# A change to a kernel

A Trainium2 kernel in raw Bass. Each change is traced through the code before it is run; then its result is given, and at the end why.

## The inputs

From the reference program:

~~~python
D_MODEL = 1024
BATCH = 1
SEQ = 256
DEPTH = 2
CTX_LEN = 256
GRID_W = 64
N_EVEN = (DEPTH + 1) // 2
N_ODD = DEPTH // 2
EPS = 1e-6
NEG_INF = -1e30
ATT_HEADS = 8
ATT_KV_HEADS = 2
ATT_GROUP = ATT_HEADS // ATT_KV_HEADS
ATT_HEAD_DIM = 64
WINDOW = 128
ATT_BLOCK = 128
ROPE_BASE = 10000.0
DN_HEADS = 8
DN_HEAD_DIM = 64
DN_WIDTH = DN_HEADS * DN_HEAD_DIM
DN_CONV = 5
DN_CHUNK = 64
HYB_SPLITS = (ATT_HEADS * ATT_HEAD_DIM, ATT_KV_HEADS * ATT_HEAD_DIM, ATT_KV_HEADS * ATT_HEAD_DIM,
              3 * DN_WIDTH, DN_WIDTH, 2 * DN_HEADS, 2 * DN_HEADS)
HYB_IN = sum(HYB_SPLITS)
HYB_MIX = ATT_HEADS * ATT_HEAD_DIM + DN_WIDTH
SSM_D_INNER = 2 * D_MODEL
SSM_HEAD_DIM = 64
SSM_HEADS = SSM_D_INNER // SSM_HEAD_DIM
SSM_GROUPS = 4
SSM_STATE = 128
SSM_CONV = 5
SSM_CHUNK = 128
SSM_CONV_DIM = SSM_D_INNER + 2 * SSM_GROUPS * SSM_STATE
SSM_SPLITS = (SSM_D_INNER, SSM_CONV_DIM, 2 * SSM_HEADS)
SSM_IN = sum(SSM_SPLITS)
FFN_DIM = 2816
FFN_CONV = 3
f32 = jnp.float32
~~~

The reference program's inputs, by name, type and shape:

~~~text
x: float32 [1, 256, 1024]
c: float32 [1, 1024]
ctx: float32 [1, 256, 1024]
c_ctx: float32 [1024]
mod_w: float32 [2, 1024, 6144]
mod_b: float32 [2, 6144]
norm_mix_g: float32 [2, 1024]
norm_ffn_g: float32 [2, 1024]
ffn_up: float32 [2, 1024, 5632]
ffn_conv: float32 [2, 3, 5632]
ffn_down: float32 [2, 2816, 1024]
hyb_w_in: float32 [1, 1024, 2848]
hyb_w_out: float32 [1, 1024, 1024]
att_sink: float32 [1, 8]
dn_conv: float32 [1, 5, 1536]
dn_a_log: float32 [1, 2, 8]
dn_dt_bias: float32 [1, 2, 8]
dn_norm_g: float32 [1, 64]
ssm_w_in: float32 [1, 1024, 5184]
ssm_conv: float32 [1, 5, 3072]
ssm_a_log: float32 [1, 2, 32]
ssm_dt_bias: float32 [1, 2, 32]
ssm_d: float32 [1, 32]
ssm_norm_g: float32 [1, 2048]
ssm_w_out: float32 [1, 2048, 1024]
final_g: float32 [1024]
~~~

## The kernel

This version passes the check below. Parts that the changes do not touch are left out, as marked.

~~~python
from contextlib import ExitStack
import numpy as np
import concourse.bass as bass
from concourse import mybir
ALU = mybir.AluOpType
ACT = mybir.ActivationFunctionType
AXX = mybir.AxisListType.X
F32 = mybir.dt.float32
F32R = mybir.dt.float32r
P = 128
D = 1024
KD = D // P
LC = 256
LL = 256
T = LC + LL
# ... lines 16 to 18 left out
AH, AKV, HD = 8, 2, 64
# ... lines 20 to 29 left out
SH = SI // 64
# ... lines 31 to 46 left out
COL = {}
# ... lines 48 to 50 left out
        COL[_name] = _at
# ... lines 52 to 79 left out
        for par in range(2):
# ... lines 81 to 85 left out
    step = np.ones((P, T))
    step[:, ::SC] = 0.0
    last, first = np.zeros((P, P)), np.zeros((P, P))
# ... lines 89 to 96 left out
        self.sem, self.base = sem, 0
    def at(self, n):
        return self.base + n
    def end(self, n):
        self.base += n
# ... lines 102 to 106 left out
        self.sem, self.base = sem, base
    def at(self, n):
        return self.base + n
def take(tallies, counts):
    return tuple(t.take(n) for t, n in zip(tallies, counts))
class Chain:
    def __init__(self, sem):
        self.sem, self.n = sem, 0
    def link(self, eng, ins):
        self.n += 1
        ins.then_inc(self.sem, 1)
        eng.wait_ge(self.sem, self.n)
class Stream:
    def __init__(self, raw, landed):
        self.raw, self.landed = raw, landed
        self.plan, self.need, self.total, self.issued = [], [], [0, 0], 0
        self.kinds = {"split": 0, "mod": 0, "extra": 0}
    def add(self, kind, parts):
        g = len(self.plan)
        self.plan.append((kind, self.kinds[kind], parts))
        self.kinds[kind] += 1
        self.total[g % 2] += 16 * len(parts)
        self.need.append(self.total[g % 2])
        return g
class Core:
    pass
def hyb_loads(k, w):
    r = w.rearrange("(k p) n -> p k n", p=P)
    s = k.stream
    first = None
    for a in range(2):
        parts = []
        for j in range(2):
            for par in range(2):
                c0 = (4 * par + 2 * a + j) * HD
                parts.append(((j * P + par * HD, HD), r[:, :, c0:c0 + HD]))
        g = s.add("split", parts)
        first = g if first is None else first
    s.add("split", [((0, 2 * P), r[:, :, AH * HD:AH * HD + 2 * P])])
    s.add("split", [((0, 32), r[:, :, C_BA:C_BA + 32]), ((32, 16), r[:, :, C_BA + 16:C_BA + 32])])
    for c0 in (C_DQKV + DNW, C_DQKV, C_DQKV + 2 * DNW, C_DZ):
# ... lines 148 to 150 left out
def col_loads(k, w, c0, c1, width=2 * P):
# ... lines 152 to 155 left out
def pair_loads(k, w, mod=None, g0=0, first=()):
    r = w.rearrange("(k p) n -> p k n", p=P)
    slots = []
    for c in range(KF):
# ... lines 160 to 164 left out
        if mod is not None and 2 <= c < 18:
            g, h = divmod(c - 2, 2)
            half = mod.rearrange("(h k p) n -> h p k n", k=4, p=P)[h]
# ... lines 168 to 177 left out
def att_row_loads(k, w, extra):
    slots = []
    for half in (1, 0):
        parts = []
        for par in range(2):
            rows = w[4 * par * HD:(4 * par + 4) * HD, half * 512:half * 512 + 512]
# ... lines 184 to 196 left out
def issue_loads(k, sp, upto):
    s = k.stream
    upto = min(upto, len(s.plan))
    while s.issued < upto:
        g = s.issued
        kind, n, parts = s.plan[g]
        if g >= 2:
            was, m, _ = s.plan[g - 2]
            if was == "split":
# ... lines 206 to 213 stand in the diff
            if part[0] in ("rows", "rows4"):
                dst = s.raw[:, g % 2, :].rearrange("p (k n) -> p k n", k=4 if part[0] == "rows4" else 2)
                if part[1] is not None:
                    dst = dst[part[1] * HD:part[1] * HD + HD]
                src = part[2]
            else:
                (c0, w), src = part
                dst = s.raw[:, g % 2, :].rearrange("p (k n) -> p k n", k=KD)[:, :, c0:c0 + w]
            sp.dma_start(dst, src).then_inc(s.landed[g % 2], 16)
        s.issued += 1
def await_load(k, eng, g):
    eng.wait_ge(k.stream.landed[g % 2], k.stream.need[g])
def split_hi(k, act, g, width=None):
    n = k.stream.plan[g][1]
    await_load(k, act, g)
    if n >= 2:
# ... lines 230 to 235 stand in the diff
    dve.wait_ge(k.hi_done.sem, n + 1)
    raw, hi = view(k, k.stream.raw[:, g % 2, :], width), view(k, k.whi[:, n % 2, :], width)
    lo = view(k, k.wlo[:, n % 2, :], width)
    dve.tensor_tensor(lo, raw, hi.bitcast(F32), ALU.subtract).then_inc(k.lo_done.sem, 1)
def split_hi_quarter(k, act, g, i):
    n = k.stream.plan[g][1]
    w = slice(i * KD * P // 2, i * KD * P // 2 + KD * P // 2)
    if i == 0:
        await_load(k, act, g)
        act.wait_ge(k.w_used.sem, n - 1)
    ins = act.activation(k.whi[:, n % 2, w], k.stream.raw[:, g % 2, w], ACT.Copy)
    if i == 3:
        ins.then_inc(k.hi_done.sem, 1)
def split_lo_quarter(k, dve, g, i):
# ... lines 250 to 254 left out
    ins = dve.tensor_tensor(k.wlo[:, n % 2, w], k.stream.raw[:, g % 2, w], k.whi[:, n % 2, w].bitcast(F32), ALU.subtract)
    if i == 3:
        ins.then_inc(k.lo_done.sem, 1)
def split_lo_half(k, dve, g, h):
    n = k.stream.plan[g][1]
    w = slice(h * KD * P, h * KD * P + KD * P)
    if h == 0:
        await_load(k, dve, g)
        dve.wait_ge(k.hi_done.sem, n + 1)
    ins = dve.tensor_tensor(k.wlo[:, n % 2, w], k.stream.raw[:, g % 2, w], k.whi[:, n % 2, w].bitcast(F32), ALU.subtract)
    if h == 1:
        ins.then_inc(k.lo_done.sem, 1)
def extra_hi(k, act, g):
    await_load(k, act, g)
    act.activation(k.xhi[:, k.stream.plan[g][1] % 2, :], k.stream.raw[:, g % 2, :], ACT.Copy).then_inc(k.x_hi_done.sem, 1)
# ... lines 270 to 288 stand in the diff
    else:
# ... lines 290 to 322 stand in the diff
            c = COL["norm_ffn_g" if which else "norm_mix_g"] + layer * KD
# ... lines 324 to 330 stand in the diff
            "norm_mix_g": a["norm_mix_g"], "norm_ffn_g": a["norm_ffn_g"], "final_g": a["final_g"],
            "mod_b0": a["mod_b"][0], "mod_b1": a["mod_b"][1],
# ... lines 333 to 336 left out
                x = x.rearrange("a b ... -> (a b) ...") if len(x.shape) > 2 else x.rearrange("a b -> (a b)")
            return x.rearrange("(r n) -> r n", n=P)
# ... lines 339 to 346 stand in the diff
        mm_done = k.tallies["gemm"][0]
        NX = KD + len(ROWS)
# ... lines 349 to 354 stand in the diff
            return xnorm[:, c, :]
        def load_mod(eng, g):
            for half in range(2):
                r = a["mod_w"][0].rearrange("(h k p) n -> h p k n", k=4, p=P)[half]
                eng.dma_start(k.mod_early[g][:, 4 * half:4 * half + 4, :], r[:, :, g * 512:g * 512 + 512]).then_inc(k.mod_in[g], 16)
        @block.sync
        def _(sp):
# ... lines 362 to 369 stand in the diff
            pool.memset(k.condpad[:, :, :], 0.0).then_inc(k.s_set, 1)
# ... lines 371 to 379 stand in the diff
            act.dma_start(crow[0:8, :], flat(a["c_ctx"])).then_inc(k.s_early, 16)
            act.dma_start(crow[8:16, :], flat(a["c"])).then_inc(k.s_early, 16)
            n = 0
            for t, parts in enumerate(ROWS):
                at = 0
                for name, cnt in parts:
                    if name.startswith("ffn_conv"):
                        r0 = {"a": 0, "b": P, "c": 2 * P}[name[-1]]
                        act.dma_start(rows[at:at + cnt, t, :], ffn_rows[r0:r0 + cnt, :]).then_inc(k.s_rows, 16)
                    elif name == "dn_norm_g":
                        for half in range(2):
                            act.dma_start(rows[at:at + 1, t, half * HD:half * HD + HD], a["dn_norm_g"]).then_inc(k.s_rows, 16)
# ... lines 392 to 397 left out
            act.dma_start(k.sinkrow[0:1, 0:AH], a["att_sink"]).then_inc(k.s_rows, 16)
            act.dma_start(k.sinkrow[0:1, AH:AH + SH], a["ssm_d"]).then_inc(k.s_rows, 16)
            act.dma_start(k.dncol[32:48, 0:1], column(a["dn_a_log"][0])).then_inc(k.s_rows, 16)
            act.dma_start(k.dncol[32:48, 1:2], column(a["dn_dt_bias"][0])).then_inc(k.s_rows, 16)
            act.dma_start(k.smcol[0:2 * SH, 0:1], column(a["ssm_a_log"][0])).then_inc(k.s_rows, 16)
            act.dma_start(k.smcol[0:2 * SH, 1:2], column(a["ssm_dt_bias"][0])).then_inc(k.s_rows, 16)
            assert n + 6 == k.n_rows
            act.wait_ge(k.s_turn.sem, k.s_turn.at(1))
            act.wait_ge(k.s_set, 1)
            act.activation(k.condpad[:, :, 14:16].rearrange("p k s -> p s k"),
                           k.pb[6][:, 0:16].rearrange("p (s k) -> p s k", s=2), ACT.Silu).then_inc(k.s_cond, 1)
# ... lines 409 to 442 stand in the diff
                for t in range(T // P):
                    mm = pe.transpose(x_bank(c)[:, t * P:t * P + P], xtok[:, t, c * P:c * P + P], k.ident)
# ... lines 445 to 536 stand in the diff
        mm = pe.matmul(out, wh, xh, start=(start and n == 0), stop=False)
        if frees is not None and n == 0:
            mm.then_inc(frees, 1)
        pe.matmul(out, wh, xl, start=False, stop=False)
        mm = pe.matmul(out, wl, xh, start=False, stop=(stop and n == last))
    return mm
def conv_taps(k, dve, acc, bank, w, taps, n_seg):
    half = taps // 2
# ... lines 545 to 547 left out
    for n, j in enumerate(order):
# ... lines 549 to 551 left out
        ins = dve.scalar_tensor_tensor(out=ao, in0=bo, scalar=w(j), in1=ao, op0=ALU.mult, op1=ALU.add)
# ... lines 553 to 557 left out
    for par in range(2):
        one = k.ident[0:n, 2 * c + par:2 * c + par + 1]
        mm = pe.matmul(out[par * HD:par * HD + HD, :], bc(one, [n, HD]), rows, start=True, stop=True)
# ... lines 561 to 563 left out
def stage_hyb_attention(k, a, d, g0, hT, lT, qkvT, zT, gt, attq, cath, catl):
# ... lines 565 to 567 left out
    with ExitStack() as st:
        def sb(name, shape, dt=F32):
            return st.enter_context(nc.sbuf_tensor(name, shape, dt))
# ... lines 571 to 583 left out
        step = rt[:, :, :].rearrange("p a n -> p (a n)")[0:16, :]
        mm_done, seed_done, out_done, silu_done = k.tallies["gemm"]
        sq_done, ss_done, se_done, gate_done, scan_done, step_done, col_done, cc_done, dd_done, ex_done = k.tallies["dp"]
# ... lines 587 to 706 left out
            def sums(n):
                pe.wait_ge(bs_done.sem, bs_done.at(n + 1))
                for c in range(4):
                    pe.wait_ge(sq_done.sem, sq_done.at(4 * n + c + 1))
                    mm = pe.matmul(B_BANK[0:16, :], d.rowsum[:, 4 * (1 - n) + c, :], zT[:, c, :], start=(c == 0), stop=(c == 3))
                mm.then_inc(ss_done.sem, 1)
# ... lines 713 to 959 left out
    for t, cnt in zip(k.tallies["gemm"], (NC, 12, NC, 12)):
        t.end(cnt)
    for t, cnt in zip(k.tallies["dp"], (8, 2, 2, 3, 2, 2, 1, 1, 1, 2)):
        t.end(cnt)
    for t, cnt in zip(k.tallies["att"], (48, 1, 5, 5, 1, 1, 2 * NP, NP, 2 * NP, NT, NT, NT, NT, NT, NT, NT, 2 * NP, 2 * NP, NP, NT, NT, NT)):
# ... lines 965 to 970 left out
    def __init__(self, k, layer, gate, g, n_slots, pairs_of, t0, up=None, opens=False, ynorm=None, parts=1):
        self.k, self.layer, self.gate, self.g, self.n_slots, self.pairs_of, self.t0 = k, layer, gate, g, n_slots, pairs_of, t0
# ... lines 973 to 977 left out
        self.norm = None
# ... lines 979 to 982 left out
    def pe(self, pe, after=None, first=0):
# ... lines 984 to 1056 left out
        ns = self.k.stream.plan[self.g[s]][1]
        return ns, *(w[:, ns % 2, :].rearrange("p (k n) -> p k n", k=n) for w in (self.k.whi, self.k.wlo))
    def att(self, pe, m, c, frees=None):
        _, wh, wl = self.weights(0 if m >= 4 else 1, 4)
# ... lines 1061 to 1064 left out
        _, wh, wl = self.weights(2, 2)
# ... lines 1066 to 1096 left out
        self.pe(pe, after, first=3)
class Squares:
    def __init__(self, k, row, sq, acc, sq_done, acc_done):
        self.k, self.row, self.sq, self.acc, self.sq_done, self.acc_done = k, row, sq, acc, sq_done, acc_done
# ... lines 1101 to 1110 left out
        first = self.sq[:, 0, :] if j == 1 else self.acc[:, :]
# ... lines 1112 to 1119 left out
        self.k, self.layer, self.which, self.row, self.slots = k, layer, which, row, slots
        self.t0, self.n = row.t0, row.n
        self.hT, self.lT, self.xn, self.r = hT, lT, b.xn, b.r
# ... lines 1123 to 1137 left out
        k, rows = self.k, 32 * self.nt
# ... lines 1139 to 1142 left out
        rows = 32 * self.nt
# ... lines 1144 to 1146 left out
        k, rows = self.k, 32 * self.nt
# ... lines 1148 to 1185 left out
        wh = k.ahead_hi[:, :].rearrange("p (k n) -> p k n", k=KD)
        wl = k.ahead_lo[:, :].rearrange("p (k n) -> p k n", k=KD)
# ... lines 1188 to 1214 left out
class PartNorm:
    def __init__(self, k, layer, which, row, hT, lT, b, slots):
        self.k, self.layer, self.which, self.row, self.b, self.slots = k, layer, which, row, b, slots
        self.n, self.wide, self.hT, self.lT = row.n, row.wide, hT, lT
        self.nt = self.wide // P
        row.norm = self
# ... lines 1221 to 1233 left out
    def xn(self, n):
        return self.b.pxn[:, n % 4, 0:self.wide]
    def tmp(self, m):
        return self.b.ptmp[:, m, 0:self.wide]
    def act_carry(self, act, m):
        row = self.row
        act.wait_ge(row.out_done.sem, row.out_done.at(m + 1))
        act.activation(self.tmp(m), row.bank(m)[:, row.cols(1)], ACT.Copy,
                       scale=self.k.mod[:, row.layer, row.gate * KD + m, self.seg(1):self.seg(1) + 1]).then_inc(self.tmp_done.sem, 1)
# ... lines 1243 to 1255 left out
    def pool_add(self, pool, p, j):
# ... lines 1257 to 1259 left out
        first = self.sq(KD * p) if j == 1 else self.acc(p)
# ... lines 1261 to 1275 left out
    def act_root(self, act, p):
        k, rows = self.k, 32 * self.nt
        act.wait_ge(self.sum_done.sem, self.sum_done.at(p + 1))
        act.activation(self.b.pr[0:rows, p, :], k.pb[ROW_BANKS[0]][0:rows, 0:P], ACT.Sqrt, bias=k.eps[0:rows, 0:1],
                       scale=1.0 / D).then_inc(self.root_done.sem, 1)
# ... lines 1281 to 1284 left out
    def rstd(self, p):
        return self.k.pb[ROW_BANKS[1 + p]]
    def pe_spread(self, pe, p):
        k, rows, out_done = self.k, 32 * self.nt, self.row.out_done
# ... lines 1289 to 1303 left out
    def act_hi(self, act, n):
# ... lines 1305 to 1307 left out
        act.activation(self.part(self.hT, p, c), self.xn(n), ACT.Identity,
                       bias=k.mod[:, self.layer, 3 * self.which * KD + c, s:s + 1]).then_inc(self.hi_done.sem, 1)
    def dve_lo(self, dve, n):
        k, (p, c) = self.k, divmod(n, KD)
        s = self.seg(p)
        dve.wait_ge(self.hi_done.sem, self.hi_done.at(n + 1))
        dve.scalar_tensor_tensor(out=self.part(self.lT, p, c), in0=self.xn(n), scalar=k.mod[:, self.layer, 3 * self.which * KD + c, s:s + 1],
                                 in1=self.part(self.hT, p, c).bitcast(F32), op0=ALU.add, op1=ALU.subtract).then_inc(self.lo_done.sem, 1)
# ... lines 1316 to 1319 left out
            self.pe_spread(pe, 0)
    def pe_first_slots(self, pe, mm_done):
# ... lines 1322 to 1329 stand in the diff
                for i in range(4):
                    if p == 0 and kk == 0:
                        pe.wait_ge(row.out_done.sem, row.out_done.at(KD + 5 + i))
                    (wh, wl), m = weights[i // 2], i % 2
                    mm = split_matmuls(pe, k.pb[COL_BANKS[i]][:, row.cols(p)],
# ... lines 1335 to 1383 left out
class FfnUp:
    def __init__(self, k, layer, slots, after, norm, gh, gl, acc, mods=None, paired=False):
        self.mods, self.paired = mods, paired
        self.slots = slots + [after]
        self.k, self.layer, self.norm, self.gh, self.gl, self.acc = k, layer, norm, gh, gl, acc
# ... lines 1389 to 1400 left out
        at = COL["ffn_conv"] + self.layer * 6 * KF + (i // 2) + (i % 2) * KF
        return lambda j: self.k.par[:, at + 2 * KF * j:at + 2 * KF * j + 1]
    def pe(self, pe):
        k, hT, lT = self.k, self.norm.hT, self.norm.lT
# ... lines 1405 to 1426 left out
        k, acc = self.k, self.acc
# ... lines 1428 to 1452 left out
        k, acc = self.k, self.acc
# ... lines 1454 to 1479 left out
        sq_done, acc_done, self.sum_done, self.root_done, self.recip_done, _ = take(k.tallies["norm"], (KD, 5, 1, 1, 1, 0))
# ... lines 1481 to 1546 left out
        k.vchain.link(dve, dve.scalar_tensor_tensor(out=p, in0=p, scalar=1.0 / c, in1=e, op0=ALU.add, op1=ALU.mult))
def log1p_end(k, dve, s, p):
    k.vchain.link(dve, dve.scalar_tensor_tensor(out=p, in0=p, scalar=1.0, in1=s, op0=ALU.add, op1=ALU.mult))
# ... lines 1550 to 1554 left out
    def sb(name, shape):
        return st.enter_context(k.nc.sbuf_tensor(name, shape, F32, side="right"))
    d.rows = gt
    d.n_kc, d.n_sums = 15 * DNC, 16 + 8 * 16
    d.sums = sb("dn_selectors", [P, d.n_sums])
# ... lines 1560 to 1567 left out
    def sb(name, shape, dt=F32):
        return st.enter_context(nc.sbuf_tensor(name, shape, dt))
# ... lines 1570 to 1579 left out
def stage_delta_solve(k, d, qkvT, zT, of, ob, hi, lo, row, upto):
# ... lines 1581 to 1596 left out
    with ExitStack() as st:
        def sb(name, shape):
            return st.enter_context(nc.sbuf_tensor(name, shape, F32))
        dec = sb("decay", [P, 8, DNC])
        AT, Tm, Om, Xm = d.AT, d.Tm, d.Om, d.Xm
        S = sb("dn_state", [P, 2, 8, DNC])
# ... lines 1603 to 1618 left out
        def at(j):
            return AT[:, j % 4, :, :]
# ... lines 1621 to 1649 left out
        def _(pe):
# ... lines 1651 to 1740 left out
            for pi in range(NP):
                for lv in range(LV):
# ... lines 1743 to 1751 left out
                            mm = pe.matmul(XY(l)[q, r * DNC:r * DNC + DNC], Om[q, l, r, :], Tm[q, (2 * pi + l) % 4, r, :], start=True, stop=True)
                        mm.then_inc(x_done.sem, 1)
# ... lines 1754 to 1760 stand in the diff
                        pe.wait_ge(xc_done.sem, xc_done.at(e + 1))
                        if e < 2:
# ... lines 1763 to 1795 left out
                                o.pe_spread(pe, 1)
            blocks = [(m, c) for m in range(4, KD) for c in range(4)]
# ... lines 1798 to 1804 stand in the diff
                    if c == 0 and m < 7:
                        pe.wait_ge(fl_done.sem, fl_done.at(m - 3))
                    elif c == 0:
                        pe.wait_ge(k.lo_done.sem, k.stream.plan[row.g[0]][1] + 1)
                    row.att(pe, m, c)
        @block.scalar
        def _(act):
# ... lines 1812 to 1837 left out
            for pi in range(NP):
                for lv in range(LV):
                    it = pi * LV + lv
                    for l in range(2):
                        e = event(pi, lv, l)
# ... lines 1843 to 1849 stand in the diff
                            out(s)
# ... lines 1851 to 1864 left out
                    else:
# ... lines 1866 to 1868 left out
                        if lv == 1:
# ... lines 1870 to 1876 stand in the diff
            act.wait_ge(ks_done.sem, ks_done.at(7))
            split_hi(k, act, row.g[1])
            out(7)
        @block.gpsimd
        def _(pool):
# ... lines 1882 to 1888 left out
            def queries(j):
# ... lines 1890 to 1892 left out
                for dr in range(2):
                    ins = pool.tensor_tensor(gt[:, dr, :, :], gt[:, dr, :, :], qkvT[:, place(0):place(4), n * DNC:n * DNC + DNC], ALU.mult)
# ... lines 1895 to 1915 left out
        def _(dve):
# ... lines 1917 to 1944 left out
            def values(j):
                n = ORDER[j]
                dve.wait_ge(kc_done.sem, kc_done.at(j + 1))
                norm = bc(d.nk[:, n, :].rearrange("p (r o) -> p r o", o=1), [P, 4, DNC])
                dve.tensor_tensor(d.kvtok[:, n, 1, :, :], v8(kv_bank(j)[:, :])[:, 4:8, :], norm, ALU.mult).then_inc(vc_done.sem, 1)
            def residue(s):
# ... lines 1951 to 1954 left out
                for dr, n in ((0, s), (1, mirror(s))):
                    v = d.kvtok[:, n, 1, :, :]
                    rr = rho[:, 4 * dr:4 * dr + 4, :]
                    ins = dve.tensor_tensor(rr, v, rr, ALU.subtract) if s > 0 else dve.tensor_copy(rr, v)
# ... lines 1959 to 1989 left out
            for pi in range(NP):
                more = pi < NP - 1
# ... lines 1992 to 1998 stand in the diff
                        dve.wait_ge(y_done.sem, y_done.at(e + 1))
                        if lv < LV - 1:
                            dve.tensor_tensor(Tm[:, (2 * pi + l) % 4, :, :], Tm[:, (2 * pi + l) % 4, :, :], v8(XY(l)[:, :]), ALU.subtract)
                        dve.tensor_tensor(d.TT[:, un, :, :], d.TT[:, un, :, :], v8(YT(l)[:, :]), ALU.subtract).then_inc(up_done.sem, 1)
# ... lines 2003 to 2030 left out
            ns = k.stream.plan[row.g[0]][1]
            raw, wh, wl = (x.rearrange("p (k m n) -> p k m n", k=4, m=4) for x in (k.stream.raw[:, row.g[0] % 2, :], k.whi[:, ns % 2, :], k.wlo[:, ns % 2, :]))
# ... lines 2033 to 2049 left out
            dve.wait_ge(zs_done.sem, zs_done.at(1))
            o.dve_gate(dve)
# ... lines 2052 to 2058 stand in the diff
        t.end(cnt)
    for t, cnt in zip(k.tallies["ds"], (NCH - 1, NCH, NCH, NCH, NCH - 1, NCH - 1, NCH, NCH, NCH - 2, 3)):
        t.end(cnt)
class DeltaOut:
    def __init__(self, k, d, of, ob, zT, hi, lo, seg, sq, rs, y, banks):
        w = slice(seg * LC, seg * LC + LC)
        self.k, self.d, self.w = k, d, w
        self.of, self.ob, self.z, self.hi, self.lo = (x[:, :, w] for x in (of, ob, zT, hi, lo))
        self.q = d.rows[0:16, 1, w]
        self.sq, self.rs, self.y = sq, rs, y
# ... lines 2069 to 2100 left out
    def dve_scale(self, dve, half):
        k = self.k
        ng = k.par[:, COL["dn_norm_g"]:COL["dn_norm_g"] + 1]
# ... lines 2104 to 2124 left out
        self.k, self.g, self.norm, self.b, self.consts = k, g, norm, b, a["k_ssm"]
# ... lines 2126 to 2160 left out
        k, b, hT, lT = self.k, self.b, self.norm.hT, self.norm.lT
# ... lines 2162 to 2225 left out
        k, b, chunks, acc = self.k, self.b, self.chunks, self.b.acc
# ... lines 2227 to 2285 left out
        k, b, acc = self.k, self.b, self.b.acc
# ... lines 2287 to 2365 left out
        self.step = kc[:, 4 * P:4 * P + T]
# ... lines 2367 to 2391 left out
        k, dtf, H2, step = self.k, self.dtf, self.H2, self.step
# ... lines 2393 to 2455 left out
        self.k, self.b, self.S, self.first, self.ynorm = k, b, S, first, ynorm
# ... lines 2457 to 2460 left out
        self.ident, self.neg, self.quad = b.cr[:, 0:P], b.cr[:, P:3 * P].rearrange("p (d n) -> p d n", d=2), b.cr[:, 3 * P:3 * P + 16]
# ... lines 2462 to 2473 left out
        D, E, Y, S, v4, over = self.D, self.E, self.Y, self.S, self.v4, self.over
        ident, neg, quad = self.ident, self.neg, self.quad
# ... lines 2476 to 2504 left out
        def sums(q):
            pe.wait_ge(self.sq_done.sem, self.sq_done.at(q + 1))
            if q == 6:
                pe.wait_ge(self.ynorm.root_done.sem, self.ynorm.root_done.at(1))
            g = q // 2
            for c in range(2):
                for h in range(2):
                    at, w = 32 * (2 * (g % 2) + h), slice(g // 2 * P, g // 2 * P + P)
                    mm = pe.matmul(k.pb[7][at:at + 32, w], k.ones[:, 0:32], b.sqy[:, q % 2, c * LL + h * P:c * LL + h * P + P],
                                   start=(q % 2 == 0 and c == 0), stop=(q % 2 == 1 and c == 1))
            mm.then_inc(self.sum_done.sem, 1)
# ... lines 2516 to 2527 left out
        D, E, Y, S, v4, over = self.D, self.E, self.Y, self.S, self.v4, self.over
# ... lines 2529 to 2564 left out
        D, E, Y, S, v4, over = self.D, self.E, self.Y, self.S, self.v4, self.over
# ... lines 2566 to 2579 left out
        D, E, Y, S, v4, over = self.D, self.E, self.Y, self.S, self.v4, self.over
# ... lines 2581 to 2718 left out
        norm = Norm(k, 1, 1, row1, h[0], h[1], b, g_up)
# ... lines 2720 to 2804 left out
def build_program(nc, a, out, until=None, dump=None):
    k = Core()
    k.nc = nc
    with ExitStack() as ctx:
        def sb(name, shape, dt=F32, stack=ctx):
            return stack.enter_context(nc.sbuf_tensor(name, shape, dt))
        def sem(name):
            return ctx.enter_context(nc.semaphore(name))
        k.xT = sb("xT", [P, KD, T])
        k.base = sb("base_consts", [P, 2 * P + 16])
        k.ident = k.base[:, 0:P]
        k.pick = k.base[:, 2 * P:2 * P + 16]
        k.par = sb("params", [P, len(ROWS) * P])
        k.mod = sb("mod", [P, 2, 48, 2])
        k.gain = sb("mod_gain", [P, 2, 2, KD, 2])
        k.condpad = ctx.enter_context(nc.sbuf_tensor("cond_padded", [P, KD, 46], F32, side="right"))
        k.modrow = ctx.enter_context(nc.sbuf_tensor("mod_partial_sums", [P, 512], F32, side="right"))
        k.ones = sb("ones", [P, P])
        k.one1 = sb("one_column", [P, 1])
        k.eps = sb("eps", [P, 1])
        k.scratch = sb("scratch", [P, 1])
        k.bcast = sb("head_params", [P, AH + SH])
        k.sinkrow = sb("head_param_row", [1, AH + SH])
        k.dncol = sb("dn_gate_cols", [48, 4])
        k.smcol = sb("ssm_gate_cols", [2 * SH, 4])
        raw = sb("w_raw", [P, 2, KD * 2 * P])
        k.pb = [ctx.enter_context(nc.psum_tensor(f"bank{i}", [P, 512], F32)) for i in range(8)]
        k.stream = Stream(raw, [sem(f"w_landed{i}") for i in range(2)])
        k.hi_done, k.lo_done, k.w_used, k.mod_used = (Tally(sem(n)) for n in ("w_hi", "w_lo", "w_used", "mod_used"))
# ... lines 2834 to 2861 left out
        g_sout, _ = row_loads(k, a["ssm_w_out"][0], SI // P // 2)
        k.ahead = up_parts(up1, 0)
        g_up1 = pair_loads(k, a["ffn_up"][1], first=(None,))
        g_down1, _ = row_loads(k, a["ffn_down"][1], KF // 2)
# ... lines 2866 to 2876 left out
        def put(name, kb, shape, dt=F32):
            return nc.alloc_sbuf_tensor_at(name, shape, dt, offset=base + int(kb * 1024))
        cath, catl = put("cat_att_hi", 0, [P, 4, T], F32R), put("cat_att_lo", 8, [P, 4, T], F32R)
        ctx.enter_context(nc.sbuf_tensor("cat_att_place", [P, 4096], F32))
# ... lines 2881 to 2883 left out
        d.kc = put("dn_consts", 64, [P, d.n_kc])
        with ExitStack() as l0:
            qkvT = sb("dn_qkv", [P, 12, T], stack=l0)
            with ExitStack() as st:
                attq = sb("att_qkv", [P, 6, T], stack=st)
                hT, lT = acts(st, "h0", KD, T)
                ring(st, "hyb")
                k.mod_early = [put(f"mod_early{g}", 16 * g, [P, KD, 512]) for g in range(3)] + [put("mod_early3", 68, [P, KD, 512])]
# ... lines 2892 to 2898 stand in the diff
                stage_hyb_attention(k, a, d, g_hyb, hT, lT, qkvT, zT, gt, attq, cath, catl)
# ... lines 2900 to 2973 left out
~~~

## The check

Each version is built for the chip and then run in the instruction-level simulator with its race detector on. The run must end, and the outputs must be finite and agree with the reference within bounds. A version can fail by a data race, a semaphore race, a deadlock, NaN or inf, wrong values, a read of memory that it has not written, or a refusal by the build. The simulator fills memory that was never written with NaN and refuses most reads of bytes that still belong to an earlier tile. The race detector takes semaphore waits and drains, with what follows from them, as order. Queue order serves between TensorE's matmuls and transposes, except in the row-tile case below; on another engine it does not order a compute instruction's write after an earlier compute instruction's read, whatever the distance. It also counts as data races, when nothing orders them, two engines on one PSUM bank and 32-partition quadrant, reads included; two matmuls from different row tiles of one tiling mode into one bank and quadrant; and two Pool instructions in which different Q7 cores both read or both write the same 16 partitions, the cores being counted from each operand's start partition. A wait on an engine's compute instruction covers its earlier compute instructions. Most reads of SBUF or PSUM bytes last written under another tensor's name are refused, padding included.

## Change 1, to the kernel above

~~~diff
--- before.py
+++ after.py
@@ -206,8 +206,8 @@
                 sp.wait_ge(k.hi_done.sem, m + 1)
                 sp.wait_ge(k.lo_done.sem, m + 1)
             elif was == "extra":
-                sp.wait_ge(k.x_hi_done.sem, m + 1)
-                sp.wait_ge(k.x_lo_done.sem, m + 1)
+                sp.wait_ge(k.x_hi_done.sem, k.x_hi_done.at(m + 1))
+                sp.wait_ge(k.x_lo_done.sem, k.x_lo_done.at(m + 1))
             else:
                 sp.wait_ge(k.mod_used.sem, m + 1)
         for part in parts:
@@ -230,6 +230,23 @@
         act.wait_ge(k.w_used.sem, n - 1)
     raw, hi = view(k, k.stream.raw[:, g % 2, :], width), view(k, k.whi[:, n % 2, :], width)
     act.activation(hi, raw, ACT.Copy).then_inc(k.hi_done.sem, 1)
+def first_hi(k, act, g, h):
+    n = k.stream.plan[g][1]
+    w = slice(h * KD * P, h * KD * P + KD * P)
+    if h == 0:
+        await_load(k, act, g)
+    ins = act.activation(k.whi[:, n % 2, w], k.stream.raw[:, g % 2, w], ACT.Copy)
+    ins.then_inc(k.x_hi_done.sem if h == 0 else k.hi_done.sem, 1)
+def first_lo(k, dve, g, h):
+    n = k.stream.plan[g][1]
+    w = slice(h * KD * P, h * KD * P + KD * P)
+    if h == 0:
+        await_load(k, dve, g)
+        dve.wait_ge(k.x_hi_done.sem, k.x_hi_done.at(1))
+    else:
+        dve.wait_ge(k.hi_done.sem, n + 1)
+    ins = dve.tensor_tensor(k.wlo[:, n % 2, w], k.stream.raw[:, g % 2, w], k.whi[:, n % 2, w].bitcast(F32), ALU.subtract)
+    ins.then_inc(k.x_lo_done.sem if h == 0 else k.lo_done.sem, 1)
 def split_lo(k, dve, g, width=None):
     n = k.stream.plan[g][1]
     await_load(k, dve, g)
@@ -270,19 +287,19 @@
 def extra_lo(k, dve, g):
     await_load(k, dve, g)
     e = k.stream.plan[g][1]
-    dve.wait_ge(k.x_hi_done.sem, e + 1)
+    dve.wait_ge(k.x_hi_done.sem, k.x_hi_done.at(e + 1))
     dve.tensor_tensor(k.xlo[:, e % 2, :], k.stream.raw[:, g % 2, :], k.xhi[:, e % 2, :].bitcast(F32), ALU.subtract).then_inc(k.x_lo_done.sem, 1)
 def view(k, slot, width):
     if width is None:
         return slot
     return slot.rearrange("p (k n) -> p k n", k=KD)[:, :, 0:width]
-MOD_BATCHES = ((0, 4), (4, 12), (12, 16), (16, 24))
+MOD_BATCHES = ((0, 2), (1, 3), tuple(range(4, 12)), tuple(range(12, 16)), tuple(range(16, 24)))
 def mod_batch(g):
-    return next(n for n, (a, b) in enumerate(MOD_BATCHES) if a <= g < b)
+    return next(n for n, groups in enumerate(MOD_BATCHES) if g in groups)
 def mod_products(k, pe, m):
     g, half = divmod(m, 2)
     n = mod_batch(g)
-    a, b = MOD_BATCHES[n]
+    i, last = MOD_BATCHES[n].index(g), len(MOD_BATCHES[n]) - 1
     if g < len(k.mod_early):
         pe.wait_ge(k.mod_in[g], 32)
         w = k.mod_early[g][:, 4 * half:4 * half + 4, :]
@@ -290,33 +307,39 @@
         load = k.mod_load[m]
         await_load(k, pe, load)
         w = k.stream.raw[:, load % 2, :].rearrange("p (k n) -> p k n", k=4)
-    if half == 0 and g == a and n > 0:
+    if half == 0 and i == 0 and n > 0:
         pe.wait_ge(k.mod_out, n)
-    c = 14 - 2 * (g - a)
+    c = 14 - 2 * i
     for j in range(4):
         mm = pe.matmul(k.pb[7][32 * j:32 * j + 32, :], k.condpad[:, 4 * half + j, c:c + 32], w[:, j, :],
-                       start=(half == 0 and g == a), stop=(half == 1 and g == b - 1))
+                       start=(half == 0 and i == 0), stop=(half == 1 and i == last))
     mm.then_inc(k.mod_used.sem, 1)
 def mod_row(k, act, n):
-    act.wait_ge(k.mod_used.sem, 2 * MOD_BATCHES[n][1])
+    act.wait_ge(k.mod_used.sem, 2 * sum(len(b) for b in MOD_BATCHES[:n + 1]))
     act.activation(k.modrow[:, :], k.pb[7][:, :], ACT.Copy).then_inc(k.mod_rowed, 1)
 def mod_turn(k, pe, n):
     pe.wait_ge(k.mod_rowed, n + 1)
-    a, b = MOD_BATCHES[n]
-    w = 2 * (b - a)
+    w = 2 * len(MOD_BATCHES[n])
     for j in range(4):
         mm = pe.matmul(k.pb[7][:, w * j:w * j + w], k.modrow[:, j * P:j * P + P], k.pick[:, 0:w], start=True, stop=True)
     mm.then_inc(k.mod_turned, 1)
 def mod_bias(k, dve, n):
-    a, b = MOD_BATCHES[n]
-    layer, i = divmod(a, 12)
-    ng = b - a
+    groups = MOD_BATCHES[n]
+    layer, i = divmod(groups[0], 12)
+    ng, step = len(groups), groups[1] - groups[0]
     dve.wait_ge(k.mod_turned, n + 1)
-    at = COL[f"mod_b{layer}"] + 4 * i
-    bias = k.par[:, at:at + 4 * ng].rearrange("p (g j s) -> p g j s", j=4, s=1).to_broadcast([P, ng, 4, 2])
-    mod = k.mod[:, layer, 4 * i:4 * i + 4 * ng, :].rearrange("p (g j) s -> p g j s", j=4)
+    at, r = COL[f"mod_b{layer}"] + 4 * (i - i % step), i % step
+    bias = k.par[:, at:at + 4 * ng * step].rearrange("p (g r j s) -> p r g j s", r=step, j=4, s=1)[:, r, :, :, :].to_broadcast([P, ng, 4, 2])
+    mod = k.mod[:, layer, 4 * (i - r):4 * (i - r) + 4 * ng * step, :].rearrange("p (g r j) s -> p r g j s", r=step, j=4)[:, r, :, :, :]
     turned = k.pb[7][:, 0:8 * ng].rearrange("p (j g s) -> p g j s", j=4, s=2)
     dve.tensor_tensor(mod, turned, bias, ALU.add).then_inc(k.mod_out, 1)
+    if step == 2:
+        dve.wait_ge(k.mod_out, n + 1)
+        c = COL["norm_mix_g"] + 4 * r
+        gb = k.par[:, c:c + 4].rearrange("p (m s) -> p m s", s=1).to_broadcast([P, 4, 2])
+        k.vchain.link(dve, dve.scalar_tensor_tensor(out=k.gain[:, 0, 0, 4 * r:4 * r + 4, :], in0=k.mod[:, 0, 8 + 4 * r:12 + 4 * r, :],
+                                                    scalar=1.0, in1=gb, op0=ALU.add, op1=ALU.mult))
+        return
     for which, at in enumerate((2, 8)):
         if i <= at < i + ng:
             dve.wait_ge(k.mod_out, n + 1)
@@ -324,7 +347,7 @@
             gb = k.par[:, c:c + KD].rearrange("p (m s) -> p m s", s=1).to_broadcast([P, KD, 2])
             k.vchain.link(dve, dve.scalar_tensor_tensor(out=k.gain[:, layer, which, :, :], in0=k.mod[:, layer, 4 * at:4 * at + KD, :],
                                                         scalar=1.0, in1=gb, op0=ALU.add, op1=ALU.mult))
-def stage_start(k, a, hT, lT, first, xtok, rows, crow, sq, acc, r, xnorm):
+def stage_start(k, a, hT, lT, first, xtok, rows, crow, sq, r, xnorm):
     nc = k.nc
     with ExitStack() as st:
         src = {
@@ -339,8 +362,7 @@
         def column(x):
             return x.rearrange("a b -> (a b)").rearrange("(r n) -> r n", n=1)
         ffn_rows = flat(a["ffn_conv"])
-        n_mod = len(k.mod_early)
-        sq_done, acc_done, sum_done, root_done, recip_done, spread_done = k.tallies["norm"]
+        sq_done, _, sum_done, root_done, recip_done, spread_done = k.tallies["norm"]
         xn_done, hi_done, lo_done = k.tallies["xnorm"]
         h_done, = k.tallies["hnorm"]
         hl_done = k.s_hl
@@ -349,6 +371,9 @@
         block = st.enter_context(nc.Block())
         def x_bank(c):
             return k.pb[c % 6]
+        def row_bank(t):
+            return k.pb[t] if t < 5 else k.pb[6][:, 384:512]
+        head_bank = k.pb[2][:, 256:384]
         def h(c):
             return xtok[:, c % 4, 0:T]
         def xn(c):
@@ -362,8 +387,11 @@
             for t in range(T // P):
                 s = a["ctx"] if t < 2 else a["x"]
                 sp.dma_start(xtok[:, t, :], s[0, (t % 2) * P:(t % 2) * P + P, :]).then_inc(k.s_in, 16)
-            for g in range(2):
-                load_mod(sp, g)
+            load_mod(sp, 0)
+            load_mod(sp, 2)
+            issue_loads(k, sp, first + 1)
+            load_mod(sp, 1)
+            load_mod(sp, 3)
             issue_loads(k, sp, first + 4)
         @block.gpsimd
         def _(pool):
@@ -371,9 +399,6 @@
             pool.memset(k.ones[:, :], 1.0).then_inc(k.s_set, 1)
             pool.memset(k.eps[:, :], EPS).then_inc(k.s_set, 1)
             pool.memset(k.one1[:, :], 1.0).then_inc(k.s_set, 1)
-            pool.wait_ge(k.s_in, 16 * (T // P))
-            for g in range(2, n_mod):
-                load_mod(pool, g)
         @block.scalar
         def _(act):
             act.dma_start(k.base[:, :], a["k_base"]).then_inc(k.s_early, 16)
@@ -409,34 +434,50 @@
             for c in range(KD):
                 act.wait_ge(k.s_copy.sem, k.s_copy.at(c + 1))
                 if c >= 2:
-                    act.wait_ge(acc_done.sem, acc_done.at(c - 1))
+                    act.wait_ge(sum_done.sem, sum_done.at(c - 1))
                 act.activation(sq[:, c % 2, :], k.xT[:, c, :], ACT.Square).then_inc(sq_done.sem, 1)
+            act.wait_ge(k.s_set, 3)
+            act.activation(k.scratch[0:1, 0:1], k.eps[0:1, 0:1], ACT.Sqrt)
+            act.wait_ge(sum_done.sem, sum_done.at(KD))
+            act.activation(r[:, :], k.pb[6][:, 0:P], ACT.Sqrt, bias=k.eps[:, 0:1], scale=1.0 / D).then_inc(root_done.sem, 1)
             act.wait_ge(k.s_rows, 16 * k.n_rows)
             act.activation(k.dncol[32:48, 2:3], k.dncol[32:48, 0:1], ACT.Exp).then_inc(k.s_exp, 1)
             act.activation(k.smcol[0:2 * SH, 2:3], k.smcol[0:2 * SH, 0:1], ACT.Exp).then_inc(k.s_exp, 1)
-            act.wait_ge(sum_done.sem, sum_done.at(1))
-            act.activation(r[:, :], k.pb[6][:, 0:P], ACT.Sqrt, bias=k.eps[:, 0:1], scale=1.0 / D).then_inc(root_done.sem, 1)
-            split_hi(k, act, first)
-            split_hi(k, act, first + 1)
             mod_row(k, act, 0)
+            first_hi(k, act, first, 0)
             def high(c):
                 act.wait_ge(hl_done.sem, hl_done.at(c + 1))
                 act.wait_ge(h_done.sem, h_done.at(c + 1))
                 act.activation(hT[:, c, :], h(c), ACT.Copy).then_inc(hi_done.sem, 1)
             act.wait_ge(hl_done.sem, hl_done.at(1))
             for c in range(KD):
+                if c == 4:
+                    high(3)
+                    first_hi(k, act, first, 1)
+                    mod_row(k, act, 1)
+                    act.wait_ge(hl_done.sem, hl_done.at(5))
                 if c >= 4:
                     act.wait_ge(lo_done.sem, lo_done.at(c - 3))
                 act.activation(h(c)[:, 0:LC], xn(c)[:, 0:LC], ACT.Identity, bias=k.mod[:, 0, c, 0:1],
                                scale=k.gain[:, 0, 0, c, 0:1]).then_inc(h_done.sem, 1)
-                if c >= 1:
+                if c >= 1 and c != 4:
                     high(c - 1)
             high(KD - 1)
+            split_hi(k, act, first + 1)
         @block.tensor
         def _(pe):
             pe.wait_ge(k.s_early, 48)
             pe.transpose(k.pb[6][:, 0:16], crow[0:16, :], k.ident[0:16, 0:16]).then_inc(k.s_turn.sem, 1)
             pe.wait_ge(k.s_in, 16 * (T // P))
+            def modulate(g):
+                mod_products(k, pe, 2 * g)
+                mod_products(k, pe, 2 * g + 1)
+            def sums(c):
+                pe.wait_ge(sq_done.sem, sq_done.at(c + 1))
+                for t in range(T // P):
+                    mm = pe.matmul(k.pb[6][32 * t:32 * t + 32, 0:P], k.ones[:, 0:32], sq[:, c % 2, t * P:t * P + P],
+                                   start=(c == 0), stop=(c == KD - 1))
+                mm.then_inc(sum_done.sem, 1)
             for c in range(KD):
                 if c >= 6:
                     pe.wait_ge(k.s_copy.sem, k.s_copy.at(c - 5))
@@ -445,92 +486,93 @@
                 mm.then_inc(k.s_turn.sem, 1)
             pe.wait_ge(k.s_set, 4)
             pe.wait_ge(k.s_cond, 1)
-            def modulate(g):
-                mod_products(k, pe, 2 * g)
-                mod_products(k, pe, 2 * g + 1)
+            for c in range(KD):
+                sums(c)
             modulate(0)
             pe.wait_ge(k.s_rows, 16 * k.n_rows)
             pe.wait_ge(k.s_copy.sem, k.s_copy.at(KD))
             for t, parts in enumerate(ROWS):
                 n = sum(c for _, c in parts)
-                pe.transpose(k.pb[t][:, 0:n], rows[0:n, t, :], k.ident[0:n, 0:n]).then_inc(k.s_turn.sem, 1)
-            pe.matmul(k.pb[6][:, 0:AH + SH], k.ones[0:1, :], k.sinkrow[0:1, :], start=True, stop=True).then_inc(k.s_turn.sem, 1)
-            modulate(1)
-            pe.wait_ge(acc_done.sem, acc_done.at(KD))
-            pe.wait_ge(k.s_copy.sem, k.s_copy.at(NX + 1))
-            for t in range(T // P):
-                mm = pe.matmul(k.pb[6][32 * t:32 * t + 32, 0:P], k.ones[:, 0:32], acc[:, t * P:t * P + P], start=True, stop=True)
-            mm.then_inc(sum_done.sem, 1)
+                if t == 5:
+                    pe.wait_ge(root_done.sem, root_done.at(1))
+                pe.transpose(row_bank(t)[:, 0:n], rows[0:n, t, :], k.ident[0:n, 0:n]).then_inc(k.s_turn.sem, 1)
+            pe.wait_ge(k.s_copy.sem, k.s_copy.at(KD + 3))
+            pe.matmul(head_bank[:, 0:AH + SH], k.ones[0:1, :], k.sinkrow[0:1, :], start=True, stop=True).then_inc(k.s_turn.sem, 1)
             pe.wait_ge(recip_done.sem, recip_done.at(1))
             for t in range(T // P):
                 mm = pe.matmul(k.pb[5][:, t * P:t * P + P], bc(k.ident[:, 32 * t:32 * t + 1], [P, P]), r[:, :], start=True, stop=True)
             mm.then_inc(spread_done.sem, 1)
             modulate(2)
-            modulate(3)
             mod_turn(k, pe, 0)
             ns = k.stream.plan[first][1]
-            pe.wait_ge(k.hi_done.sem, ns + 1)
-            pe.wait_ge(k.lo_done.sem, ns + 1)
             wh = k.whi[:, ns % 2, :].rearrange("p (k n) -> p k n", k=KD)
             wl = k.wlo[:, ns % 2, :].rearrange("p (k n) -> p k n", k=KD)
+            pe.wait_ge(k.s_copy.sem, k.s_copy.at(KD + 2))
             for c in range(KD):
+                if c == 0:
+                    pe.wait_ge(k.x_lo_done.sem, k.x_lo_done.at(1))
+                if c == 4:
+                    modulate(1)
+                    modulate(3)
+                    mod_turn(k, pe, 1)
+                    pe.wait_ge(k.hi_done.sem, ns + 1)
+                    pe.wait_ge(k.lo_done.sem, ns + 1)
                 pe.wait_ge(hi_done.sem, hi_done.at(c + 1))
                 pe.wait_ge(lo_done.sem, lo_done.at(c + 1))
                 for m in range(2):
-                    w = slice(m * P, m * P + P)
-                    mm = split_matmuls(pe, k.pb[m][:, :], [(wh[:, c, w], wl[:, c, w], hT[:, c, :], lT[:, c, :])],
+                    mm = split_matmuls(pe, k.pb[m][:, :], [(wh[:, c, m * P:m * P + P], wl[:, c, m * P:m * P + P], hT[:, c, :], lT[:, c, :])],
                                        start=(c == 0), stop=(c == KD - 1))
                     if c == KD - 1:
                         mm.then_inc(mm_done.sem, 1)
         @block.vector
         def _(dve):
-            def add(c):
-                dve.wait_ge(sq_done.sem, sq_done.at(c + 1))
-                if c == 0:
-                    dve.tensor_copy(acc[:, :], sq[:, 0, :]).then_inc(acc_done.sem, 1)
-                else:
-                    dve.wait_ge(acc_done.sem, acc_done.at(c))
-                    dve.tensor_tensor(acc[:, :], acc[:, :], sq[:, c % 2, :], ALU.add).then_inc(acc_done.sem, 1)
             for c in range(KD):
                 dve.wait_ge(k.s_turn.sem, k.s_turn.at(c + 2))
                 dve.tensor_copy(k.xT[:, c, :], x_bank(c)[:, :]).then_inc(k.s_copy.sem, 1)
-                if c >= 1:
-                    add(c - 1)
-            add(KD - 1)
+            dve.wait_ge(root_done.sem, root_done.at(1))
+            dve.reciprocal(r[:, :], r[:, :]).then_inc(recip_done.sem, 1)
             for t, parts in enumerate(ROWS):
                 n = sum(c for _, c in parts)
                 dve.wait_ge(k.s_turn.sem, k.s_turn.at(KD + t + 2))
-                dve.tensor_copy(k.par[:, t * P:t * P + n], k.pb[t][:, 0:n]).then_inc(k.s_copy.sem, 1)
+                dve.tensor_copy(k.par[:, t * P:t * P + n], row_bank(t)[:, 0:n]).then_inc(k.s_copy.sem, 1)
             dve.wait_ge(k.s_turn.sem, k.s_turn.at(NX + 2))
-            dve.tensor_copy(k.bcast[:, :], k.pb[6][:, 0:AH + SH]).then_inc(k.s_copy.sem, 1)
-            dve.wait_ge(k.s_exp, 2)
-            dve.tensor_scalar(k.dncol[32:48, 3:4], k.dncol[32:48, 2:3], -1.0, None, ALU.mult).then_inc(k.s_copy.sem, 1)
-            dve.tensor_scalar(k.smcol[0:2 * SH, 3:4], k.smcol[0:2 * SH, 2:3], -1.0, None, ALU.mult).then_inc(k.s_copy.sem, 1)
-            dve.wait_ge(root_done.sem, root_done.at(1))
-            dve.reciprocal(r[:, :], r[:, :]).then_inc(recip_done.sem, 1)
-            split_lo(k, dve, first)
+            dve.tensor_copy(k.bcast[:, :], head_bank[:, 0:AH + SH]).then_inc(k.s_copy.sem, 1)
             dve.wait_ge(spread_done.sem, spread_done.at(1))
-            for c in range(KD):
-                dve.tensor_tensor(xn(c), k.xT[:, c, :], k.pb[5][:, :], ALU.mult).then_inc(xn_done.sem, 1)
+            def normed(c0):
+                for c in range(c0, c0 + 4):
+                    dve.tensor_tensor(xn(c), k.xT[:, c, :], k.pb[5][:, :], ALU.mult).then_inc(xn_done.sem, 1)
+            normed(0)
             mod_bias(k, dve, 0)
             def low(c):
                 dve.wait_ge(hi_done.sem, hi_done.at(c + 1))
                 dve.tensor_tensor(lT[:, c, :], h(c), hT[:, c, :].bitcast(F32), ALU.subtract).then_inc(lo_done.sem, 1)
             for c in range(KD):
+                if c == 4:
+                    low(3)
+                    first_lo(k, dve, first, 1)
+                    normed(4)
+                    dve.wait_ge(k.s_exp, 2)
+                    dve.tensor_scalar(k.dncol[32:48, 3:4], k.dncol[32:48, 2:3], -1.0, None, ALU.mult).then_inc(k.s_copy.sem, 1)
+                    dve.tensor_scalar(k.smcol[0:2 * SH, 3:4], k.smcol[0:2 * SH, 2:3], -1.0, None, ALU.mult).then_inc(k.s_copy.sem, 1)
+                    mod_bias(k, dve, 1)
                 dve.wait_ge(xn_done.sem, xn_done.at(c + 1))
                 if c >= 4:
                     dve.wait_ge(lo_done.sem, lo_done.at(c - 3))
                 dve.tensor_scalar(h(c)[:, LC:T], xn(c)[:, LC:T], k.gain[:, 0, 0, c, 1:2], k.mod[:, 0, c, 1:2],
                                   ALU.mult, ALU.add).then_inc(hl_done.sem, 1)
-                if c >= 1:
+                if c == 0:
+                    first_lo(k, dve, first, 0)
+                if c >= 1 and c != 4:
                     low(c - 1)
             low(KD - 1)
             split_lo(k, dve, first + 1)
     k.s_turn.end(NX + 2)
     k.s_copy.end(NX + 3)
-    for t, cnt in zip(k.tallies["norm"] + k.tallies["xnorm"] + k.tallies["hnorm"], (KD, KD, 1, 1, 1, 1, KD, KD, KD, KD)):
+    for t, cnt in zip(k.tallies["norm"] + k.tallies["xnorm"] + k.tallies["hnorm"], (KD, 0, KD, 1, 1, 1, KD, KD, KD, KD)):
         t.end(cnt)
     k.s_hl.end(KD)
+    k.x_hi_done.end(1)
+    k.x_lo_done.end(1)
 def split_matmuls(pe, out, pairs, start=True, stop=True, frees=None):
     last = len(pairs) - 1
     for n, (wh, wl, xh, xl) in enumerate(pairs):
@@ -1322,8 +1364,8 @@
         k, row = self.k, self.row
         x = [k.stream.plan[g][1] for g in self.slots[0:2]]
         weights = [[w[:, e % 2, :].rearrange("p (k n) -> p k n", k=KD) for w in (k.xhi, k.xlo)] for e in x]
-        pe.wait_ge(k.x_hi_done.sem, x[1] + 1)
-        pe.wait_ge(k.x_lo_done.sem, x[1] + 1)
+        pe.wait_ge(k.x_hi_done.sem, k.x_hi_done.at(x[1] + 1))
+        pe.wait_ge(k.x_lo_done.sem, k.x_lo_done.at(x[1] + 1))
         for p in range(2):
             for kk in range(KD):
                 pe.wait_ge(self.lo_done.sem, self.lo_done.at(KD * p + kk + 1))
@@ -1754,7 +1796,7 @@
                     for m in mods[it]:
                         mod_products(k, pe, m)
                     if it == 12:
-                        mod_turn(k, pe, 1)
+                        mod_turn(k, pe, mod_batch(4))
                     for l in range(2):
                         e = event(pi, lv, l)
                         un = ORDER[2 * pi + l]
@@ -1798,7 +1840,7 @@
             for n, (name, s) in enumerate(tail):
                 piece(name, s)
                 if n == 0:
-                    mod_turn(k, pe, 2)
+                    mod_turn(k, pe, mod_batch(12))
                     pe.wait_ge(up_done.sem, up_done.at(NCH * LV))
                     continue
                 for m, c in blocks[2 * n - 2:2 * n]:
@@ -1843,7 +1885,7 @@
                         act.wait_ge(x_done.sem, x_done.at(e + 1))
                         act.activation(Xm[:, l, :, :], v8(XY(l)[:, :]), ACT.Copy).then_inc(xc_done.sem, 1)
                     if it == 11:
-                        mod_row(k, act, 1)
+                        mod_row(k, act, mod_batch(4))
                     for l in range(2):
                         name, s = scan.get((pi, lv, l), ("", 0))
                         if name == "ds":
@@ -1870,7 +1912,7 @@
                             o.act_root(act)
                         if lv == 4:
                             split_hi(k, act, row.g[0])
-                            mod_row(k, act, 2)
+                            mod_row(k, act, mod_batch(12))
             out(5)
             out(6)
             o.act_high(act)
@@ -1992,7 +2034,7 @@
                 for lv in range(LV):
                     it = pi * LV + lv
                     if it == 13:
-                        mod_bias(k, dve, 1)
+                        mod_bias(k, dve, mod_batch(4))
                     for l in range(2):
                         e = event(pi, lv, l)
                         un = ORDER[2 * pi + l]
@@ -2052,7 +2094,7 @@
             residue(7)
             o.dve_low(dve)
             update(7)
-            mod_bias(k, dve, 2)
+            mod_bias(k, dve, mod_batch(12))
             split_lo(k, dve, row.g[1])
     nl = NCH * LV
     for t, cnt in zip(k.tallies["di"], (NCH, NCH, NCH, NCH, NCH, NCH, NCH, nl, nl, nl, nl, nl, NCH, NCH, NCH, NCH, NCH, NCH, NCH, 1, 0)):
@@ -2892,7 +2934,7 @@
                 with ExitStack() as start:
                     stage_start(k, a, hT, lT, g_hyb, sb("xtok", [P, T // P, D], stack=start), sb("rows", [P, len(ROWS), P], stack=start),
                                 sb("cond_rows", [16, P], stack=start), sb("sq", [P, 2, T], stack=start),
-                                sb("ssq", [P, T], stack=start), sb("rstd", [P, P], stack=start),
+                                sb("rstd", [P, P], stack=start),
                                 put("x_normed", 52, [P, KD, T]))
                 if stop("norm", hT=hT, lT=lT):
                     return
~~~

### Trace

1. Hunks in order.
 - issue_loads, extra_lo and pe_first_slots: the x_hi_done/x_lo_done waits go through `.at`.
 - New first_hi/first_lo: slot halves of 1024 columns.
 - MOD_BATCHES becomes (0,2), (1,3), 4..11, 12..15, 16..23. mod_products, mod_row, mod_turn and mod_bias are rewritten (pb[7], modrow, k.mod, k.gain, mod_out).
 - stage_start: acc is gone. sums accumulates in pb[6]. Row 5 goes to pb[6][:, 384:512] and the head row to pb[2][:, 256:384]. SP issues all mod_early loads. The main loop is split at c == 4.
 - Tally ends change. Later stages name batches by mod_batch. The ssq buffer is removed.

2. SP and loads. Order: mod 0, mod 2, slot `first`, mod 1, mod 3, then up to first+4. mod_in[g] gets two DMAs of 16, and PE waits 32, the full count. Slot first+2 needs `k.hi_done.sem, m + 1` and the same for lo; the second halves post these, and each covers its engine's first half. Nothing in this stage needs first+2, so SP's wait closes no cycle. The old pool wait on s_in only delayed loads 2 and 3; their buffers (32 and 68 KB) lie clear of x_normed at 52..68.

3. sums. Act writes sq[c%2] after `sum_done.at(c - 1)`: at c=2 it needs sum_done 1, and sums(0) was the reader of half 0; at c=7 it needs 6, covering sums(5). PE reaches sums(0) after eight rounds of transposes; those at c=6,7 wait s_copy 1 and 2, which DVE posts without act. No cycle.
 Each t writes its own quadrant of pb[6], start at c=0 and stop at c=7, so no start clears another's bits. Silu's earlier read of pb[6] is closed by PE's s_cond wait. Values equal the old sum.

4. pb[6] again. Does row 5 collide with act's root read? `if t == 5: pe.wait_ge(root_done...)` closes it; root depends only on sums and memsets, not on rows. A seventh row is excluded, since the old head matmul would have overwritten it in pb[6].

5. Head bank. PE waits `KD + 3`: DVE has copied rows 0, 1, 2, so bank 2 has no pending read. DVE is then on banks 3, 4, 6 and reads pb[2] after s_turn NX+2. Count: 1 + 8 + rows + 1 = NX+2. s_copy: 8 + rows + 1 + 2 = NX+3. Both ends agree. Spread writes pb[5] after x copy 5 (KD waited) and after recip.

6. Removed waits. The old PE waited `k.s_copy.at(NX + 1)` before the sums, so DVE's root wait implied that all its own row copies had finished. Now mod_bias(0) reads k.par for mod_b0 after spread_done and mod_turned, whose PE chain carries only KD+3: rows 0 to 2. The Trainium skill's VectorE page says that the drain does not make a same-engine read after write safe. Is mod_b0 in rows 0 to 2? ROWS is left out, so this stays a condition. Its source list begins with norm_mix_g, norm_ffn_g, final_g, mod_b0 (16+16+8+48 = 88 rows), which suggests an early tile. norm_mix_g is safe anywhere: `dve.wait_ge(k.mod_out, n + 1)` comes first and covers the earlier copies.

7. Modulation arithmetic. Batch 0: g=0, i=0, c=14, start; g=2, i=1, c=12, stop at half 1. mod_row(0) waits 4, mod_row(1) waits 8, the batch from group 4 waits 24. mod_turn width 4, columns 4j + 2g + s, matching turned "(j g s)".
 mod_bias(0): step 2, r 0, k.mod 0..3 and 8..11. mod_bias(1): i=1, r=1, start 4*(1-1)=0, picks 4..7 and 12..15; gain 4..7 comes from mod 12..15. Step 1 gives r 0 and the old views. Bias shape is [P,2,4,1] broadcast to [P,2,4,2], equal to mod and turned.

8. pb[7] and modrow reuse. modulate(1) waits mod_out 1, posted after DVE read pb[7]. mod_row(1) overwrites modrow after mod_used 8, which follows mod_turn(0) on PE. Each PE write has act's or DVE's read closed before it.

9. Middle of the loop. Act at c=4: high(3), first_hi half 1, mod_row(1) on mod_used 8, then hl_done 5. PE reaches modulate(1) after c=3, needing lo_done 4. DVE at c=4 does low(3) first, posting 4; then first_lo half 1 on k.hi_done, which act posts before mod_row; then mod_bias(1) on mod_turned 2. PE turns after mod_rowed 2. Act then gets hl_done 5. The circle opens at low(3), so there is no deadlock. Skipping high/low(c-1) at c=4 loses nothing: high(3) and low(3) ran already, and 4..7 follow at c=5,6,7 and the tail.

10. Main operands. PE c=0..3 reads k slices 0..3 of 256, columns 0..1023, after x_lo_done 1, which follows x_hi_done 1. c=4..7 waits k.hi_done and k.lo_done ns+1. Banks 0 and 1 were released by KD+2. Modulations inside the accumulation touch only pb[7]. h(4) reuses xtok slot 0 after lo_done 1, covering act's and DVE's reads. Act reads xn 0..3 after hl_done 1 and xn 4..7 after hl_done 5, each after its normed half and gain link. normed(4) reads pb[5], which PE has not rewritten.

11. first_lo half 0 stands after c=0's hl post, when act has already passed first_hi half 0 without needing hl. split_hi(first+1) now ends act, and split_lo(first+1) ends DVE; both count to 2 as before. x_hi_done.end(1) shifts the base, and the printed extra waits use it; extra e posts to e+2, which at(e+1) equals.

12. Later stages. it==11, 12, 13 use mod_batch(4)=2; the tail uses mod_batch(12)=3. The calls for groups 16..23 are in left-out lines; if they held a literal 3 they would now name the wrong batch, but nothing printed shows that. The other uses of the x semaphores printed are all converted.

13. Weighing. No printed line gives a certain fault. The riskiest new access is mod_bias(0) reading k.par without the old NX+1 wait; `pe.wait_ge(k.s_copy.sem, k.s_copy.at(KD + 3))` closes it if mod_b0 lies in the first three rows, as its place in the list suggests. Failing that, a data race would come first; a stale batch number in unseen lines comes second. The forecast is a pass.

Verdict before the run: it passes the check (chance of passing: 71 in 100).

### Result

The version failed with a data race.

~~~text
RaceCondition: Single-core race (core 0)
WRITE(h0_lo) without proper synchronization with prior op WRITE(mod_early3_55) that updates mod_in3 to 16, but this WRITE only waited on mod_in3 >= 0. The prior op is SDMA packets on HWDGE queue of SP (qSPDynamicHW) engines 0,1,2,3,4,5,6,7,8,9,10,11,12,13,14,15 (#14 on engine 0).
Prior Instruction I-74 :  SP DMACopy out=[dt.float32@mod_early3_55_set:[[4096, 128], [512, 4], [1, 512]]] in=[dt.float32@in_mod_w_set+1536:[[6144, 128], [786432, 4], [1, 512]]] queue=qSPDynamicHW mode=Copy oob_is_err=True cce_op=AluOpType.bypass single_packet=False ant_dge_precooked=True  update:S[mod_in3]+=16
Current Instruction I-464 : DVE TensorTensor wait:S[xnorm_hi]>=1 out=[dt.float32r@h0_lo_set:[[4096, 128], [1, 512]]] in=[dt.float32@xtok_set:[[4096, 128], [1, 512]], dt.float32@h0_hi_set:[[4096, 128], [1, 512]]] op=AluOpType.subtract  update:S[xnorm_lo]++1
~~~

## Trying a fix

The message names low(0), instruction I-464, writing slice 0 of h0_lo over bytes filled by I-74, the first-half load of group 3 at mod_early3, without order after mod_in3 reaches 16. Formerly modulate(3) preceded every h0_lo write. Now it stands at c == 4, behind PE waits for lo_done 1 to 4, so low(0) to low(3) overwrite weights not yet used. Likely h0 follows the 12 KB attq, putting h0_hi at 52..68 and h0_lo at 68..84, exactly over mod_early3. Waiting in low(0) would deadlock with the late product. Moving both products forward would undo the split. Only 68..76 must be vacated: the first half fits at 60..68 if normed(4) follows mod_bias(1); the second half may stay at 76..84.

~~~diff
--- before.py
+++ after.py
@@ -303,5 +303,5 @@
     if g < len(k.mod_early):
         pe.wait_ge(k.mod_in[g], 32)
-        w = k.mod_early[g][:, 4 * half:4 * half + 4, :]
+        w = k.mod_early[g][half][:, :, :]
     else:
         load = k.mod_load[m]
@@ -382,5 +382,5 @@
             for half in range(2):
                 r = a["mod_w"][0].rearrange("(h k p) n -> h p k n", k=4, p=P)[half]
-                eng.dma_start(k.mod_early[g][:, 4 * half:4 * half + 4, :], r[:, :, g * 512:g * 512 + 512]).then_inc(k.mod_in[g], 16)
+                eng.dma_start(k.mod_early[g][half][:, :, :], r[:, :, g * 512:g * 512 + 512]).then_inc(k.mod_in[g], 16)
         @block.sync
         def _(sp):
@@ -551,9 +551,9 @@
                     low(3)
                     first_lo(k, dve, first, 1)
-                    normed(4)
                     dve.wait_ge(k.s_exp, 2)
                     dve.tensor_scalar(k.dncol[32:48, 3:4], k.dncol[32:48, 2:3], -1.0, None, ALU.mult).then_inc(k.s_copy.sem, 1)
                     dve.tensor_scalar(k.smcol[0:2 * SH, 3:4], k.smcol[0:2 * SH, 2:3], -1.0, None, ALU.mult).then_inc(k.s_copy.sem, 1)
                     mod_bias(k, dve, 1)
+                    normed(4)
                 dve.wait_ge(xn_done.sem, xn_done.at(c + 1))
                 if c >= 4:
@@ -2931,5 +2931,6 @@
                 hT, lT = acts(st, "h0", KD, T)
                 ring(st, "hyb")
-                k.mod_early = [put(f"mod_early{g}", 16 * g, [P, KD, 512]) for g in range(3)] + [put("mod_early3", 68, [P, KD, 512])]
+                k.mod_early = [[put(f"mod_early{g}_{h}", kb, [P, 4, 512]) for h, kb in enumerate(at)]
+                               for g, at in enumerate(((0, 8), (16, 24), (32, 40), (60, 76)))]
                 with ExitStack() as start:
                     stage_start(k, a, hT, lT, g_hyb, sb("xtok", [P, T // P, D], stack=start), sb("rows", [P, len(ROWS), P], stack=start),
~~~

Group 3 then occupies 60..68 and 76..84. Slices 4 to 7 of x_normed are written only after mod_turned 2, hence after modulate(3), and h0_hi and h0_lo slices 4 to 7 follow. mod_bias(1) never needed normed(4), so no cycle is added, and no space is. The risks are the inferred address layout, a use of mod_early in a left-out line and a later fault the first one hid. mod_bias(0) ran before I-464 without complaint. Passing is more likely than not. Chance of passing: 82 in 100.

The patched version passed the check.

The run confirms that vacating 68..76 cures the fault; nothing was run on a chip. The layout of `h0` rests on left-out lines, `acts` and the value of `base` among them, and stays likely, though the pass agrees with it. Given up is one overlap: `normed(4)` now waits for batch 1's turn through `mod_bias(1)`. The batch split and late products stay. Eight further KiB elsewhere for the first half would spare that wait, if free.

## Why change 1 failed

`put` gives a tensor a fixed offset over memory that the stack also hands out, so a byte may pass from one name to another only while every use of it so far under the earlier name is ordered before its next write under the later one. Before the change PE ran `modulate(3)` ahead of `mod_turn(k, pe, 0)`, so that the turn, `mod_bias` and the gains carried the order to each write of `lT`.

A chip would be harmed: the Trainium skill's page on DMA gives the completion semaphore as the order that a kernel has, and `low(0)` to `low(3)` precede PE's read. An early DMA has its weights overwritten; a late one can overwrite `lT`.

The trace in hindsight. Step 2 went wrong. It said of loads 2 and 3 that "their buffers (32 and 68 KB) lie clear of x_normed at 52..68", and tested nothing else against 68 to 84. Step 10 repeated the gap: "Modulations inside the accumulation touch only pb[7]" counts the PSUM write and forgets the SBUF read of `mod_early3`.

The code gave the clue. `cat_att_place` is 16 KiB, `dn_qkv` 24 and `att_qkv` 12: together 52, the offset of `x_normed`. So `x_normed` likely lies on `h0_hi`, and `mod_early3`, 16 KiB further, on `h0_lo`. The moved `modulate(3)` should then have prompted the question of what first overwrites its weights.

Step 6's doubt about `mod_b0` is no fault in the check: the patched version has the same waits before `mod_bias(0)`. Step 13 was therefore wrong to call that read the riskiest new access; the riskiest was the delayed read of `mod_early3`.

To carry over. When a change delays the read of a buffer placed at a fixed offset, add up the allocations under that offset and check that every write of those bytes under a later name still follows the load's semaphore and that read. Bytes that neither the load nor the delayed read touches are free of this: in the patched version `low(0)` to `low(3)` still write other slices of `h0_lo` before `modulate(3)`.
